# A change to a kernel

A Trainium2 kernel in Tile. Each change is traced through the code before it is run; then its result is given, and at the end why.

## The inputs

From the reference program:

~~~python
D_MODEL = 2048
BATCH = 1
SEQ = 256
DEPTH = 1
CHUNK = 64
Q_BLOCK = 128
ROPE_THETA = 500000.0
EPS = 1e-6
NEG_INF = -1e30
N_BRANCHES = 2
MLA_HEADS = 8
MLA_NOPE = 128
MLA_ROPE = 64
MLA_V = 128
MLA_Q_RANK = 512
MLA_KV_RANK = 256
DSA_HEADS = 8
DSA_KV_HEADS = 2
DSA_GROUP = DSA_HEADS // DSA_KV_HEADS
DSA_HEAD_DIM = 128
DSA_ROT = DSA_HEAD_DIM // 4
IDX_HEADS = 16
IDX_DIM = 64
IDX_ROT = IDX_DIM // 4
DSA_TOPK_MAX = 256
PEER_HEADS = 8
PEER_N_KEYS = 128
PEER_N_EXPERTS = PEER_N_KEYS * PEER_N_KEYS
PEER_KEY_DIM = 128
PEER_TOPK = 16
PEER_TOKEN_BLOCK = 128
IN_SIZES = (
    MLA_Q_RANK,
    MLA_KV_RANK,
    MLA_ROPE,
    DSA_HEADS * DSA_HEAD_DIM,
    DSA_KV_HEADS * DSA_HEAD_DIM,
    DSA_KV_HEADS * DSA_HEAD_DIM,
    IDX_HEADS * IDX_DIM,
    IDX_DIM,
    IDX_HEADS,
    N_BRANCHES * D_MODEL,
)
IN_WIDTH = sum(IN_SIZES)
D_MIX = D_MODEL
MLSTM_WIDTH = D_MIX // 2
MLSTM_HEADS = 4
MLSTM_HEAD_DIM = MLSTM_WIDTH // MLSTM_HEADS
MLSTM_CHUNK = 128
CONV_WIDTH = 4
def setup_inputs(seed=0):
    out = dict(first_inputs(seed))
    for name, value in second_inputs(seed + 1).items():
        if name != "x":
            out[name + "_2"] = value
    return out
def setup_inputs(seed=0):
    import zlib
    import numpy as np
    out = dict(_drawn_inputs(seed))
    spreads = {}
    factors = {}
    for name, (base, spread) in spreads.items():
        noise = np.random.default_rng([zlib.crc32(name.encode()), seed]).standard_normal(out[name].shape)
        drawn = base * np.exp(spread * noise) if base else spread * noise
        out[name] = __import__('jax').numpy.asarray(drawn.astype(out[name].dtype))
    for name, factor in factors.items():
        out[name] = (out[name] * factor).astype(out[name].dtype)
    return out
~~~

## The kernel

This version passes the check below. Parts that the changes do not touch are left out, as marked.

~~~python
from contextlib import ExitStack
import numpy as np
import concourse.bass as bass
import concourse.tile as tile
from concourse import mybir
dt = mybir.dt
F32, F32R, F16, U32, I32 = dt.float32, dt.float32r, dt.float16, dt.uint32, dt.int32
AF = mybir.ActivationFunctionType
OP = mybir.AluOpType
AX = mybir.AxisListType
P = 128
T = 256
TB = 2
D = 2048
KD = D // P
EPS = 1e-6
LOW = -3.0e38
SOON = 800
class Halves:
    def __init__(self, tiles, h):
        self.tiles, self.h = tiles, h
    def __getitem__(self, at):
        i, a = divmod(at[1].start, self.h)
        return self.tiles[i][at[0], a:a + at[1].stop - at[1].start]
class Ctx:
    def __init__(self, ctx, tc):
        self.tc, self.nc = tc, tc.nc
        nc = self.nc
        pool = lambda name, bufs, **kw: ctx.enter_context(tc.tile_pool(name=name, bufs=bufs, **kw))
        self.const = pool("const", 1)
# ... lines 31 to 36 stand in the diff
        nc.gpsimd.memset(self.pad3.tile([P, 112], F32, name="pad"), 0.0)
        self.ps = pool("psum", 2, space=bass.MemoryType.PSUM)
        it = self.const.tile([P, P], F32, name="iota_f")
        nc.gpsimd.iota(it, pattern=[[1, P]], base=0, channel_multiplier=-1,
                       allow_small_or_imprecise_dtypes=True)
        self.diff = it
        self.ident = self.const.tile([P, P], F32, name="ident")
        nc.vector.tensor_scalar(self.ident, it, 0.0, None, op0=OP.is_equal)
        self.iota = self.const.tile([P, P], F16, name="iota_h")
        nc.gpsimd.iota(self.iota, pattern=[[1, P]], base=0, channel_multiplier=0,
                       allow_small_or_imprecise_dtypes=True)
        self.half_pi = self.const.tile([P, 1], F32, name="half_pi")
        nc.vector.memset(self.half_pi, float(np.pi / 2))
        self.x = self.state.tile([P, TB, D], F32, name="x")
        self.sq = self.small.tile([P, TB, 4], F32, name="x_sq")
        self.sq2 = self.small.tile([P, TB, 4], F32, name="x_sq2")
        self.twice, self.first, self.normed, self.done, self.fused = False, {}, {}, set(), {}
# ... lines 54 to 58 left out
        self.lo = [None, None]
# ... lines 60 to 66 left out
    def load_x(self, src, tb):
        for c in range(4):
            cc = slice(c * 512, (c + 1) * 512)
            self.nc.sync.dma_start(self.x[:, tb, cc], src[tb * P:(tb + 1) * P, cc])
            self.square(self.x[:, tb, cc], self.sq[:, tb, c:c + 1])
    def square(self, src, dst):
        junk = self.ps.tile([P, 512], F32, name="ps_u", bufs=2)
        self.nc.scalar.activation(junk, src, AF.Square, accum_out=dst)
    def add_x(self, tb, c, ps, last=True):
        xx = self.x[:, tb, c * 512:(c + 1) * 512]
        self.nc.vector.tensor_tensor(xx, xx, ps, op=OP.add)
        if last:
            self.square(xx, self.sq[:, tb, c:c + 1])
    def sum_sq(self, tb, sq):
        ss = self.small.tile([P, 1], F32, name="ss", bufs=4)
        self.nc.vector.tensor_reduce(ss, sq[:, tb], AX.X, OP.add)
        return ss
    def gain(self, g, pool, tag, bufs):
        gb = pool.tile([P, D], F32, name="gain", tag=tag, bufs=bufs)
        self.nc.gpsimd.dma_start(gb, bass.AP(tensor=g.tensor, offset=g.offset, ap=[[0, P], [1, D]]))
        return gb
    def normed_cols(self, tb, c):
        if tb not in self.normed:
            self.normed[tb] = self.wp.tile([P, D], F32, name="normed", tag="big", bufs=2)
        return self.normed[tb][:, c * 512:(c + 1) * 512]
    def ahead(self, eng, tb, c, gb):
        cc = slice(c * 512, (c + 1) * 512)
        eng.tensor_tensor(self.normed_cols(tb, c), self.x[:, tb, cc], gb[:, cc], op=OP.mult)
        self.done.add((tb, c))
    def norm_begin(self, tb):
        v = self.nc.vector
        ss = self.sum_sq(tb, self.sq)
        if self.twice:
            s2 = self.sum_sq(tb, self.sq2)
            e = self.small.tile([P, 1], F32, name="rs_e", bufs=2)
            v.tensor_scalar(e, ss, EPS / D, EPS * EPS, op0=OP.mult, op1=OP.add)
            rs = self.rsqrt(s2, 1.0 / D, e)
            self.first[tb] = ss
        else:
            rs = self.rsqrt(ss, 1.0 / D)
        for c in range(4):
# ... lines 108 to 111 left out
            elif (tb, c) not in self.done:
                v.tensor_scalar(n, self.x[:, tb, cc], rs, None, op0=OP.mult)
            elif c % 2:
                self.nc.scalar.activation(n, n, AF.Copy, scale=rs)
            else:
                v.tensor_scalar(n, n, rs, None, op0=OP.mult)
            self.done.discard((tb, c))
    def step(self, n):
        self.credit = min(self.credit, 0.0) + n
        idle = 0
        while self.credit > 0 and idle < len(self.bg):
            lane = self.bg.pop(0)
            try:
                with self.behind(self.lo[0]), self.behind(self.lo[1]):
# ... lines 126 to 131 left out
    def pin(self, lane):
        while True:
            while self.hold:
                yield 0
            with self.behind(self.lo[0]), self.behind(self.lo[1]):
# ... lines 137 to 139 left out
            yield took
    def lane(self):
        chain = []
        def run():
            while True:
                while not chain:
                    yield 0
                x = chain.pop(0)
                if x is None:
                    return
                yield from x
        self.bg.append(run())
        return chain
    def drain(self):
        while self.bg:
            self.credit = 0.0
# ... lines 156 to 170 stand in the diff
            nc.scalar.copy(hi[i], raw[i])
        for i in range(2):
            m = max(0, min(h, (2 - i) * h - pool))
            if m < h:
                self.lo[1] = nc.gpsimd.tensor_tensor(lo[i][:, m:], raw[i][:, m:], hi[i][:, m:].bitcast(F32), op=OP.subtract)
            if m:
                self.lo[0] = nc.vector.tensor_tensor(lo[i][:, :m], raw[i][:, :m], hi[i][:, :m].bitcast(F32), op=OP.subtract)
        return Halves(hi, h), Halves(lo, h)
    def products(self, items, left, half=None):
        def mm(out, w, h, start, stop):
            a, b = (w, h) if left else (h, w)
            self.last_mm = self.nc.tensor.matmul(out, lhsT=a, rhs=b, start=start, stop=stop)
        for i, (out, w, h, start, stop) in enumerate(items):
            mm(out, w[0], h[0], start, False)
            mm(out, w[0], h[1], False, False)
            if half and 4 * i >= 3 * len(items):
                half()
# ... lines 188 to 193 stand in the diff
        self.products([(ps[tb], (cut(wh, j), cut(wl, j)), (hh[:, k, tt(tb)], hl[:, k, tt(tb)]), k == first, k == last)
                       for j, k in enumerate(ks) for tb in tbs], False, half)
    def lead_products(self, ps, tiles, hh, hl, kg, n):
        for tb in range(TB):
            for i, (wh, wl) in enumerate(tiles):
                self.row_products(ps, wh, wl, hh, hl, range(i * kg, (i + 1) * kg), n, (tb,))
    def lead_cols(self, src, hh, hl, dst):
        tiles = [self.weights(src[i], pool=(2048, 1024)[i]) for i in range(2)]
        ps = [self.ps.tile([P, T], F32, name="ps_u", bufs=2) for _ in range(TB)]
        self.lead_products(ps, tiles, hh, hl, 8, T)
        pt = self.ps.tile([P, 2, T], F32, name="ps_g", bufs=2)
        for tb in range(TB):
            r = self.two.tile([P, T], F32, name="lead", tag="two_a", bufs=2)
            self.nc.scalar.copy(r, ps[tb])
            for i in range(2):
                self.nc.tensor.transpose(pt[:, i, tb * P:(tb + 1) * P], r[:, i * P:(i + 1) * P], self.ident)
        for i in range(2):
            dst(i, pt[:, i])
    def split(self, hi, lo, src):
        self.nc.scalar.copy(hi, src)
        return self.nc.vector.tensor_tensor(lo, src, hi.bitcast(F32), op=OP.subtract)
    def rstd(self, src, n, name):
        nc = self.nc
        junk = self.ps.tile([P, 512], F32, name="ps_u", bufs=2)
        ss = self.small.tile([P, 1], F32, name=name, tag="rs", bufs=2)
        nc.scalar.activation(junk[:, :n], src, AF.Square, accum_out=ss)
# ... lines 220 to 226 stand in the diff
        v.tensor_scalar(m, m, -0.5, None, op0=OP.mult)
        for _ in range(3):
            v.scalar_tensor_tensor(q, r, m, r, op0=OP.mult, op1=OP.mult)
            self.last = v.scalar_tensor_tensor(r, q, 1.5, r, op0=OP.add, op1=OP.mult)
# ... lines 231 to 241 stand in the diff
                for c in range(4):
                    ps = self.ps.tile([P, 4, P], F32, name="ps_v", bufs=4)
                    for j in range(4):
                        self.nc.tensor.transpose(ps[:, j], n[:, (4 * c + j) * P:(4 * c + j + 1) * P], self.ident)
                    kk = slice(4 * c, 4 * c + 4)
                    split = self.split(hh[:, kk, tt], hl[:, kk, tt], ps)
        if self.twice:
            def scale():
                for tb in range(TB):
                    with self.behind(split):
                        r = self.rsqrt(self.first[tb], 1.0 / D)
                    for c in range(4):
                        o = self.x[:, tb, c * 512:(c + 1) * 512]
                        with self.behind(split):
                            self.nc.vector.tensor_scalar(o, o, r, None, op0=OP.mult)
                        yield 0.4
            self.bg.append(scale())
            self.twice = False
        return hh, hl
# ... lines 261 to 268 stand in the diff
GS = 2.0 ** 15
def peer(K, wq, keys, u, v, g_out, g_next=None, dst=None, later=None):
    nc, ctx = K.nc, ExitStack()
    nq = wq.shape[0]
    split_heads = nq == NH
# ... lines 274 to 284 stand in the diff
    idx = rp.tile([P, TB, 2 * NH, SEL], U32, name="idx")
    def top16(vals, idx, s):
        nc.vector.max(vals[:, 0:8], s)
        nc.vector.max_index(idx[:, 0:8], vals[:, 0:8], s)
        nc.vector.match_replace(s, vals[:, 0:8], s, LOW)
        nc.vector.max(vals[:, 8:16], s)
        nc.vector.max_index(idx[:, 8:16], vals[:, 8:16], s)
    def first_tops(S, hp):
        for tb in range(TB):
            top16(vals[:, tb, hp], idx[:, tb, hp], S[:, tb])
            yield 1.0
    def cols(ps, w):
        K.products([(ps, [p[:, k * P:(k + 1) * P] for p in w], (hh[:, k], hl[:, k]), k == 0, k == KD - 1)
                    for k in range(KD)], True)
    chain = K.lane()
    def scores(q, qt):
        halves = 2 if split_heads else 1
        sp = [K.ps.tile([P, TB, P], F32, name="ps_g", bufs=2) for _ in range(halves)]
# ... lines 303 to 306 left out
                    nc.tensor.matmul(sp[h][:, tb], lhsT=qt[h * 64:(h + 1) * 64, tt],
                                     rhs=kt[h * 64:(h + 1) * 64, q], start=True, stop=True)
            else:
                nc.tensor.matmul(sp[0][:, tb], lhsT=qt[:, tt], rhs=kt[:, q % 2], start=True, stop=True)
        for h in range(halves):
            S = rp.tile([P, TB, P], F32, name="scores", bufs=2)
            nc.scalar.copy(S, sp[h])
            chain.append(first_tops(S, halves * q + h))
    def query(q, ps):
        qt = rp.tile([P, T], F32, name="qT", bufs=2)
        nc.scalar.copy(qt, ps)
        scores(q, qt)
    K.lead_cols(wq, hh, hl, query)
    K.step(3.0 if split_heads else 2.0)
    for q in range(2, nq):
        w = K.weights(wq[q], pool=QP)
        ps = K.ps.tile([P, T], F32, name="ps_u", bufs=2)
# ... lines 324 to 329 stand in the diff
    def routing(tb):
        v3, i3 = vals[:, tb], idx[:, tb]
        idf = i3.bitcast(F32)
        nc.vector.tensor_copy(idf, i3)
        v4 = v3.rearrange("p (h two) k -> p h two k", two=2)
        i4 = idf.rearrange("p (h two) k -> p h two k", two=2)
        cand = K.wp.tile([P, NH, NC], F32, name="cand", tag="big", bufs=2)
        o = 0
        for a0, n, m in RECTS:
            B = [P, NH, n, m]
            nc.vector.tensor_tensor(cand[:, :, o:o + n * m].rearrange("p h (a b) -> p h a b", a=n),
                                    v4[:, :, 0, a0:a0 + n, None].to_broadcast(B),
                                    v4[:, :, 1, None, 0:m].to_broadcast(B), op=OP.add)
            o += n * m
        yield 1.1
        tv = rp.tile([P, NH, SEL], F32, name="tv")
        ti = rp.tile([P, NH, SEL], U32, name="ti")
        for h in range(NH):
            top16(tv[:, h], ti[:, h], cand[:, h])
            yield 0.7
        new = lambda name, d=F32: rp.tile([P, NH, SEL], d, name=name)
        dif = new("dif")
        nc.vector.tensor_tensor(dif, tv, tv[:, :, 0:1].to_broadcast([P, NH, SEL]), op=OP.subtract)
        nc.scalar.activation(dif, dif, AF.Exp)
        p_, m1, ms, m3 = new("pos"), new("m1"), new("ms"), new("m3")
        pu, su, au = tv.bitcast(U32), ti, ms.bitcast(U32)
# ... lines 356 to 370 left out
        sm = rp.tile([P, NH], F32, name="sm")
        v.tensor_reduce(sm, dif, AX.X, OP.add)
        v.reciprocal(sm, sm)
        G = dif
# ... lines 375 to 377 left out
        for half, pf in enumerate((p_, m1)):
            oh = K.wp.tile([P, NH, SEL, SEL], F32, name="oh", tag="big", bufs=2)
# ... lines 380 to 386 left out
        idx2 = rp.tile([P, 2, HK], F32, name="idx2")
# ... lines 388 to 390 left out
        ps = K.ps.tile([P, 4, P], F32, name="ps_g", bufs=2)
# ... lines 392 to 395 left out
        nc.scalar.copy(i1T[:, tt], ps[:, 0])
        nc.scalar.copy(i2T[:, tt], ps[:, 1])
        nc.scalar.activation(gh[:, tt], ps[:, 2], AF.Copy, scale=GS)
        v.scalar_tensor_tensor(gl[:, tt], ps[:, 2], GS, gh[:, tt], op0=OP.mult, op1=OP.subtract)
        ready[tb] = True
        yield 0.5
    NJ = 64
    TG = 8
    st = {}
    def gates(r, on_pool):
        def prepare(t0):
            oh1 = K.two.tile([P, TG, P], F16, name="oh1", tag="two_a", bufs=2)
            for t in range(TG):
                e = nc.gpsimd if t < on_pool else nc.vector
                one = e.tensor_scalar(oh1[:, t], K.iota, i1T[:, t0 + t:t0 + t + 1], None, op0=OP.is_equal)
                if t < on_pool:
                    K.lo[1] = one
            oh2 = rp.tile([P, TG, NJ], F16, name="oh2", bufs=2)
            b2 = lambda a: a[:, t0:t0 + TG, None].to_broadcast([P, TG, NJ])
            nc.vector.tensor_tensor(oh2, K.iota[:, None, r * NJ:(r + 1) * NJ].to_broadcast([P, TG, NJ]),
                                    b2(i2T), op=OP.is_equal)
# ... lines 417 to 423 stand in the diff
            for t in range(TG):
                nc.tensor.matmul(ps[:, t], lhsT=oh1[:, t], rhs=rh[:, t], start=True, stop=False)
                nc.tensor.matmul(ps[:, t], lhsT=oh1[:, t], rhs=rl[:, t], start=False, stop=True)
            for q in range(4):
                nd = min(max(st["done"] - 16 * q, 0), 16)
                src = lambda a, b: ps[:, :, 16 * q + a:16 * q + b].rearrange("p t j -> p j t")
                dst = lambda a, b: st["A"][q][:, a:b, t0:t0 + TG]
                if nd:
                    nc.vector.scalar_tensor_tensor(dst(0, nd), src(0, nd), 1.0 / GS, dst(0, nd),
                                                   op0=OP.mult, op1=OP.mult)
                if nd < 16:
                    nc.scalar.activation(dst(nd, 16), src(nd, 16), AF.Copy, scale=1.0 / GS)
            st["groups"] = t0 // TG + 1
        last = None
        for t0 in range(0, T, TG):
            while not ready[t0 // P]:
                if last:
                    use(*last)
# ... lines 442 to 448 stand in the diff
            last = (t0,) + new
        use(*last)
        yield 0.9
    chain += [routing(0), routing(1), None]
    for r in range(2):
        st.update(done=0, groups=0, A=[rp.tile([P, 16, T], F32, name="acts", tag="acts", bufs=4) for _ in range(4)])
# ... lines 455 to 475 stand in the diff
        if later is not None:
            K.bg.append(K.pin(later(rp)))
            later = None
        K.hold = False
        end = r == 1
        ext = {}
        for dh in range(2):
            acc = [[K.ps.tile([P, 512], F32, name="ps_v", bufs=4) for _ in range(2)] for _ in range(TB)]
            def tile_v(jp):
                a = st["A"][jp // 8][:, (2 * jp) % 16:(2 * jp) % 16 + 2]
                ch = K.two.tile([P, 2, T], F32R, name="coef_hi", tag="two_a", bufs=2)
                cl = K.two.tile([P, 2, T], F32R, name="coef_lo", tag="two_b", bufs=2)
                K.split(ch, cl, a)
                wh, wl = K.weights(v[dh, r * NJ // 2 + jp])
                def mm(tbs, cs):
                    at = lambda jj, c: slice(jj * 1024 + c * 512, jj * 1024 + (c + 1) * 512)
                    tt = lambda tb: slice(tb * P, (tb + 1) * P)
                    K.products([(acc[tb][c], (wh[:, at(jj, c)], wl[:, at(jj, c)]), (ch[:, jj, tt(tb)], cl[:, jj, tt(tb)]),
                                 jp == 0 and jj == 0, jp == NJ // 2 - 1 and jj == 1)
                                for jj in range(2) for tb in tbs for c in cs], False)
# ... lines 496 to 508 left out
            def first_half():
                ext["g"] = K.gain(g_out, rp, "acts", 4)
                if dst is None:
                    ext["g2"] = K.gain(g_next, rp, "acts", 4)
                    ext["sum"] = rp.tile([P, TB, 1024], F32, name="sum", tag="acts", bufs=4)
# ... lines 514 to 523 left out
            for jp in range(NJ // 2 - tail):
                tile_v(jp)(range(TB), range(2))
                K.step(2.0)
                if pair and jp == 25:
# ... lines 528 to 531 left out
            mms = [tile_v(jp) for jp in range(NJ // 2 - tail, NJ // 2)]
            K.last = None
            for tb in range(TB):
                after = K.last_mm if pair and tb else None
# ... lines 536 to 545 left out
                if pair and dst is not None:
                    rs = K.rsqrt(K.sum_sq(tb, K.sq), 1.0 / D)
                    for c in (2, 0, 3, 1):
                        cc = slice(c * 512, (c + 1) * 512)
                        o = K.x[:, tb, cc]
                        if c < 2:
                            nc.scalar.activation(o, o, AF.Copy, scale=rs)
# ... lines 553 to 560 left out
def two_pi_parts(scale, n=4):
    from fractions import Fraction
    pi2 = Fraction(628318530717958647692528676655900576839433879875021, 10 ** 50)
    rest, parts = pi2 * Fraction(scale), []
    for _ in range(n):
# ... lines 566 to 574 left out
def reduce_angle(K, r, n, scales=TWO_PI_SCALES):
# ... lines 576 to 583 left out
def mix1(K, I):
# ... lines 585 to 588 left out
    ps_g = lambda shape: K.ps.tile(shape, F32, name="ps_g", bufs=2)
    ps_u = lambda shape: K.ps.tile(shape, F32, name="ps_u", bufs=2)
    ps_v = lambda shape: K.ps.tile(shape, F32, name="ps_v", bufs=4)
    nc.gpsimd.memset(wt([P, 8], "pad", 1), 0.0)
    grow = b8([P, D], "gain_row")[0:1]
# ... lines 594 to 596 left out
    gb = b8([P, D], "gain")
# ... lines 598 to 601 left out
    K.fine = 2
    tiles = []
    for tb in range(TB):
        K.load_x(I["x"], tb)
        if tb == 0:
            for c in range(4):
                cc = slice(c * 512, (c + 1) * 512)
                ps = ps_v([P, 512])
                nc.tensor.matmul(ps, lhsT=ones, rhs=grow[:, cc], start=True, stop=True)
                if c < 2:
                    nc.vector.tensor_tensor(K.normed_cols(0, c), K.x[:, 0, cc], ps, op=OP.mult)
                    K.done.add((0, c))
                else:
                    K.fused[0, c] = ps
                nc.scalar.copy(gb[:, cc], ps)
        tiles.append(K.weights(I["in_cq"][tb], pool=1024))
# ... lines 618 to 622 left out
    hh, hl = K.norm_T()
# ... lines 624 to 626 left out
    posi = K.two.tile([NF, T], I32, name="posi", tag="two_a", bufs=2)
    pap = I["positions"]
    nc.gpsimd.dma_start(posi, bass.AP(tensor=pap.tensor, offset=pap.offset, ap=[[0, NF], [1, T]]))
    gq = K.two.tile([P, 512], F32, name="gq", tag="two_b", bufs=2)
    nc.gpsimd.dma_start(gq, bass.AP(tensor=I["mla_q_norm_g"].tensor, offset=I["mla_q_norm_g"].offset, ap=[[0, P], [1, 512]]))
    gkv = K.two.tile([P, 256], F32, name="gkv", tag="two_b", bufs=2)
    nc.gpsimd.dma_start(gkv, bass.AP(tensor=I["mla_kv_norm_g"].tensor, offset=I["mla_kv_norm_g"].offset, ap=[[0, P], [1, 256]]))
    fsel = K.wp.tile([NF, 2, 3, P], F32, name="rope_sel", tag="big", bufs=2)
# ... lines 635 to 637 left out
    def tables():
        buf = K.wp.tile([NF, 4, T], F32, name="angles", tag="big", bufs=2)
# ... lines 640 to 645 left out
        nc.scalar.activation(c, n, AF.Sin, bias=K.half_pi[0:NF], scale=-1.0)
        yield 2
        for kind in range(3):
            ps = ps_g([P, 2, T])
            for k, src in enumerate((c, s)):
                nc.tensor.matmul(ps[:, k], lhsT=fsel[:, k, kind], rhs=src, start=True, stop=True)
            nc.scalar.copy(cosF[:, kind], ps[:, 0])
            nc.scalar.copy(sinF[:, kind], ps[:, 1])
            yield 1
    def rows(src, n, kg, step=2):
        ps = [(ps_g if tiles else ps_v)([P, 512]) for _ in range(TB)]
        if tiles:
            K.lead_products([p[:, :n] for p in ps], tiles, hh, hl, kg, n)
        for i in range(len(tiles), KD // kg):
            wh, wl = K.weights(src[i], kg * n)
            K.row_products([p[:, :n] for p in ps], wh, wl, hh, hl, range(i * kg, (i + 1) * kg), n)
# ... lines 662 to 666 left out
    def cols(out, w, off, nk, bh, bl):
        K.products([(out, [p[:, off + k * P:off + (k + 1) * P] for p in w], (bh[:, k], bl[:, k]), k == 0, k == nk - 1)
                    for k in range(nk)], True)
    def norm_rows(ps, n, g, dst):
        nk = n // P
        nms = []
        for tb in range(TB):
            r = K.rstd(ps[tb][:, :n], n, "rs")
            nm = K.two.tile([P, 512], F32, name="normed", tag="two_a", bufs=2)[:, :n]
            nc.vector.scalar_tensor_tensor(nm, ps[tb][:, :n], r, g, op0=OP.mult, op1=OP.mult)
            nms.append(nm)
        def rest():
            for tb, nm in enumerate(nms):
                pt = ps_g([P, 4, P])
                for i in range(nk):
                    nc.tensor.transpose(pt[:, i], nm[:, i * P:(i + 1) * P], K.ident)
                K.split(dst[:, 0, :, tb * P:(tb + 1) * P], dst[:, 1, :, tb * P:(tb + 1) * P], pt[:, :nk])
        K.defer(rest)
    def rope(dst, ps, kinds):
        raw = K.two.tile([P, T], F32, name="rope_raw", tag="two_a", bufs=2)
        nc.scalar.copy(raw, ps)
        m = wt([P, T], "rope_m", 3, tag="one")
        n = 64 if kinds == (1,) else P
        for a in range(0, n, 32):
            kind = kinds[a * len(kinds) // P]
            b = slice(a ^ 32, (a ^ 32) + 32)
            nc.vector.tensor_tensor(m[a:a + 32], raw[b], sinF[b, kind], op=OP.mult)
        for i, kind in enumerate(kinds):
            r = slice(i * P // len(kinds), (i + 1) * P // len(kinds))
            nc.gpsimd.tensor_tensor(dst[r], raw[r], cosF[r, kind], op=OP.mult)
# ... lines 697 to 703 left out
    ps = rows(I["in_kv"], 272, 4, 3)
    norm_rows(ps, 256, gkv, ckvT)
    for tb in range(TB):
        nc.scalar.activation(iw[:, tb], ps[tb][:, 256:272], AF.Copy, scale=0.25)
    ps = rows(I["in_dv"], 256, 8)
    for tb in range(TB):
        nc.scalar.copy(dv[:, tb], ps[tb][:, :256])
# ... lines 711 to 716 left out
    def in_t(i):
        w = K.weights(I["in_t"][i])
        ps = ps_u([P, T])
        cols(ps, w, 0, KD, hh, hl)
        K.flush()
        return ps
    both = K.two.tile([P, T], F32, name="k_both", tag="two_a", bufs=2)
    rope(both, in_t(0), (0, 2))
    for dst, src in ((kpe, 0), (kix, 64)):
        for i in range(2):
            for a in range(0, 64, 32):
                nc.scalar.copy(dst[64 * i + a:64 * i + a + 32, i], both[src + a:src + a + 32])
    qn = b8([P, 8, T], "q_nope")
    qp = K.wp.tile([P, 4, T], F32, name="q_pe", tag="big", bufs=2)
    for i in range(3):
        w = K.weights(I["uq"][i])
        for c in range(4):
            ps = ps_u([P, T])
            cols(ps, w, c * 512, 4, cqT[:, 0], cqT[:, 1])
            K.flush()
            if i < 2:
                nc.scalar.copy(qn[:, i * 4 + c], ps)
# ... lines 739 to 741 left out
    w = K.weights(I["uk"])
    for c in range(8):
        ps = ps_u([P, T])
        cols(ps, w, c * 256, 2, ckvT[:, 0], ckvT[:, 1])
        K.flush()
        nc.scalar.copy(kn[:, c], ps)
    va = b8([P, TB, 1024], "v_mla")
    w = K.weights(I["uv"])
    for tb in range(TB):
        tt = slice(tb * P, (tb + 1) * P)
        for c in range(2):
            ps = ps_v([P, 512])
            K.products([(ps, [p[:, k * 1024 + c * 512:k * 1024 + (c + 1) * 512] for p in w],
                         (ckvT[:, 0, k, tt], ckvT[:, 1, k, tt]), k == 0, k == 1) for k in range(2)], False)
            nc.scalar.copy(va[:, tb, c * 512:(c + 1) * 512], ps)
    def attention(dst, scores, V, scale, bias):
        for hp in range(4):
            pT = wt([P, 2, TB, T], "probsT", 1, tag="four")
            for tb in range(TB):
                n = (tb + 1) * P
                S = ps_v([P, 2, T])
# ... lines 763 to 765 left out
                e = K.two.tile([P, 2, T], F32, name="probs", tag="two_b", bufs=2)
                if bias is None:
                    m64 = S[:, :, n - 64:n]
                    nc.vector.tensor_tensor(m64, m64, mask[:, 0, None, 64:P].to_broadcast([P, 2, 64]), op=OP.add)
                    src = S
                else:
                    src = wt([P, 2, T], "biased", 1)
                    nc.vector.tensor_tensor(src[:, :, :n], S[:, :, :n],
                                            bias[:, tb, None, :n].to_broadcast([P, 2, n]), op=OP.add)
                mx = wt([P, 2], "mx")
                nc.vector.tensor_reduce(mx, src[:, :, :n], AX.X, OP.max)
                nc.vector.tensor_scalar(mx, mx, -scale, None, op0=OP.mult)
                yield 1
                sm = wt([P, 2], "sm")
                for h in range(2):
                    nc.scalar.activation(e[:, h, :n], src[:, h, :n], AF.Exp, bias=mx[:, h:h + 1], scale=scale,
# ... lines 782 to 786 left out
                tp = ps_v([P, 2, TB, P])
# ... lines 788 to 790 left out
                nc.scalar.copy(pT[:, :, :tb + 1, tb * P:(tb + 1) * P], tp[:, :, :tb + 1])
                yield 1
            o = ps_v([P, 2, T])
# ... lines 794 to 798 left out
            nc.scalar.copy(dst[:, 2 * hp:2 * hp + 2], o)
# ... lines 800 to 808 left out
    iq = K.wp.tile([P, 8, T], F32, name="iq", tag="big", bufs=2)
# ... lines 810 to 816 left out
    def indexer():
        for tb in range(TB):
            n = (tb + 1) * P
            acc = wt([P, T], "index", 1)[:, :n]
            for h in range(16):
                ps = ps_v([P, T])
                nc.tensor.matmul(ps[:, :n], lhsT=iq[:, h // 2, tb * P:(tb + 1) * P], rhs=kix[:, h % 2, :n],
                                 start=True, stop=True)
                rl = wt([P, T], "relu", 3, tag="one")
                nc.scalar.activation(rl[:, :n], ps[:, :n], AF.Relu, scale=0.125)
                nc.vector.scalar_tensor_tensor(acc, rl[:, :n], iw[:, tb, h:h + 1],
# ... lines 828 to 850 left out
    mg = wt([P, KD, T], "merged", 1)
    def gate(i, dst):
        w = K.weights(I["in_gates"][i])
        ps = ps_u([P, T])
        cols(ps, w, 0, KD, hh, hl)
        nc.scalar.activation(dst, ps, AF.Sigmoid)
    for i in range(KD):
# ... lines 858 to 861 left out
    for src in (oa, ob):
        hi, lo = b8([P, 8, T], "o_hi", F32R), b8([P, 8, T], "o_lo", F32R)
        K.split(hi, lo, src)
        oT.append((hi, lo))
    for i in range(KD):
        g1 = wt([P, T], "gate1", 3, tag="one")
        gate(KD + i, g1)
        w = K.weights(I["w_ab"][i])
        ps = ps_v([P, 2, T])
        for b in range(2):
            cols(ps[:, b], w, b * 1024, 8, *oT[b])
# ... lines 873 to 876 left out
    mh, ml = K.hT(0)
# ... lines 878 to 881 left out
def out_proj(K, src, hh, hl, gb, order=(0, 1, 2, 3), groups=((0,), (1,), (2,), (3,)), ready=None):
    nc = K.nc
    for group in groups:
        end = group[-1] == 3
        bank = lambda j: dict(name="ps_v", bufs=4) if j < 2 else dict(name="ps_u", bufs=2)
        ps = {c: [K.ps.tile([P, 512], F32, **bank(j)) for _ in range(TB)] for j, c in enumerate(group)}
        def tile_o(c, i):
            wh, wl = K.weights(src[c * 4 + i])
            def mm(*tbs):
                K.row_products(ps[c], wh, wl, hh, hl, range(4 * i, 4 * i + 4), 512, tbs, 4 * order[0], 4 * order[-1] + 3)
# ... lines 892 to 899 left out
        for c, i in seq[:len(seq) - pair]:
            if ready and c == 0:
                ready(i)
# ... lines 903 to 943 left out
def s5_prepare(K, I, dram):
    return lambda rp: _s5_prepare(K, I, dram, rp)
def _s5_prepare(K, I, dram, rp):
    nc, v, g = K.nc, K.nc.vector, K.nc.gpsimd
    prm = K.wp.tile([P, 64, NB], F32, name="s5_prm", tag="big", bufs=2)
    slot = iter(range(64))
    new = lambda n=1: (lambda s: prm[:, s[0]:s[0] + n] if n > 1 else prm[:, s[0]])([next(slot) for _ in range(n)])
    lr, li, dt_ = new(), new(), new()
    g.dma_start(prm[:, 0:3], I["s5_lam"])
    t, x, th, ar, ai, den, fr, fi = (new() for _ in range(8))
    iscr = new().bitcast(I32)
    mag, c, s = (new() for _ in range(3))
    first = new(16)
    pw = [(first[:, 2 * k], first[:, 2 * k + 1]) for k in range(8)]
    A, G = [(new(4), new(4)) for _ in range(2)]
# ... lines 959 to 967 left out
    nc.scalar.activation(c, t, AF.Sin, bias=K.half_pi, scale=-1.0)
    at = lambda z, k: (z[0][:, k], z[1][:, k])
    v.tensor_tensor(A[0][:, 0], mag, c, op=OP.mult)
    v.tensor_tensor(A[1][:, 0], mag, s, op=OP.mult)
    ai = A[1][:, 0]
    v.tensor_scalar(ar, A[0][:, 0], 1.0, None, op0=OP.subtract)
# ... lines 974 to 978 left out
    fr, fi = at(G, CH - 1)
# ... lines 980 to 998 left out
    for k in range(1, CH):
        yield from cmul(at(A, k), at(A, (k - 1) // 2), at(A, k // 2))
        yield from cmul(at(G, CH - 1 - k), (fr, fi), at(A, k - 1))
# ... lines 1002 to 1007 left out
    for k in range(1, 8):
        (a, b), (a2, b2) = pw[k - 1], pw[k]
# ... lines 1010 to 1012 left out
        v.scalar_tensor_tensor(b2, a, 2.0, b, op0=OP.mult, op1=OP.mult)
        yield 1.8
        v.tensor_tensor(t, a2, a2, op=OP.mult)
        v.tensor_tensor(x, b2, b2, op=OP.mult)
# ... lines 1017 to 1020 left out
        v.tensor_tensor(b2, b2, t, op=OP.mult)
        yield 1.3
    W = K.wp.tile([P, 2, 1024], F32, name="s5_work", tag="big", bufs=2)
# ... lines 1024 to 1038 left out
    for i in range(8):
# ... lines 1040 to 1045 left out
        for part, k, op in ((0, 1, OP.subtract), (1, 0, OP.add)):
            g.tensor_tensor(tab[:, part], big(part), fine(0), op=OP.mult)
            g.tensor_tensor(tm, big(k), fine(1), op=OP.mult)
            g.tensor_tensor(tab[:, part], tab[:, part], tm, op=op)
        dk = rp.tile([P, 4, CN], F32, name="s5_decay", tag="scores", bufs=2)
# ... lines 1051 to 1056 left out
    def expand(e, i, out, a, z, tmp, conj):
        B = [P, 4, CH, 32]
        tm = tmp.rearrange("p (b k r) -> p b k r", b=4, k=CH)
        aa = lambda part: a[:, :, part, None, :].to_broadcast(B)
        zz = lambda part: z[part][:, :, 4 * i:4 * i + 4].rearrange("p k b -> p b k")[:, :, :, None].to_broadcast(B)
        for part, op in ((0, OP.add if conj else OP.subtract), (1, OP.subtract if conj else OP.add)):
            e.tensor_tensor(out[:, :, part], aa(0), zz(part), op=OP.mult)
            yield 0.9
            e.tensor_tensor(tm, aa(1), zz(1 - part), op=OP.mult)
            yield 0.9
            e.tensor_tensor(out[:, :, part], out[:, :, part], tm, op=op)
# ... lines 1068 to 1071 left out
    def inputs(i):
        bc = rp.tile([P, 2, 4, 2, 32], F32, name="s5_bc", tag=("vals", "idx")[i % 2])
        g.dma_start(bc, I["s5_bc"][i])
        dg = rp.tile([P, 4, 32], F32, name="s5_dg", tag="scores", bufs=2)
        g.dma_start(dg, I["s5_dg"][i])
        return bc, dg
    ahead = inputs(0)
    yield 1
    for i in range(8):
        bc, dg = ahead
        yield from expand(v, i, w1, bc[:, 0], G, spare, True)
        for _ in expand(g, i, w2, bc[:, 1], A, spare2, False):
            pass
        yield 1
        pt = K.ps.tile([P, 4, P], F32, name="ps_g", bufs=2)
        for k in range(4):
            nc.tensor.transpose(pt[:, k], flat[:, k], K.ident)
        kc = K.ps.tile([P, 4, 32], F32, name="ps_g", bufs=2)
        for q in range(4):
            for part in range(2):
                nc.tensor.matmul(kc[:, q], lhsT=flat[:, 2 * q + part], rhs=bc[:, 1, q, part],
# ... lines 1093 to 1099 stand in the diff
            nc.tensor.transpose(pt[:, k], flat[:, 4 + k], K.ident)
        yield 1
        nc.scalar.copy(flat[:, 4:8], pt)
        g.dma_start(dram["w2"][i], W[:, 1])
        if i < 7:
            ahead = inputs(i + 1)
        yield 1
        g.dma_start(dram["w1"][i], flat.rearrange("p n f -> p (n f)"))
        g.dma_start(dram["kc"][i], ks.rearrange("p q o -> p (q o)"))
    dram["done"] = True
def s5_dram(K, ctx):
    dp = ctx.enter_context(K.tc.tile_pool(name="s5_dram", bufs=1, space=bass.MemoryType.DRAM))
    tile = lambda name, *shape: dp.tile(list(shape), F32, name="s5_" + name)
    return dict(w1=tile("w1", 8, P, 1024), w2=tile("w2", 8, P, 1024), kc=tile("kc", 8, P, P), tab=tile("tab", 8, P, 768),
                u=tile("u", 8, P, T), y=tile("y", 2, P, T), done=False)
def mix2(K, I, dram):
# ... lines 1116 to 1119 left out
    ps_g = lambda shape: K.ps.tile(shape, F32, name="ps_g", bufs=2)
    ps_u = lambda shape: K.ps.tile(shape, F32, name="ps_u", bufs=2)
    ps_v = lambda shape: K.ps.tile(shape, F32, name="ps_v", bufs=4)
    while not dram["done"]:
        K.credit = 0.0
        K.step(1)
    hh, hl = K.norm_T()
    def load(shape, name, src, tag=None):
        t = wt(shape, name, tag=tag) if tag != "big" else K.wp.tile(shape, F32, name=name, tag="big", bufs=2)
        nc.gpsimd.dma_start(t, src)
        return t
    w1 = K.wp.tile([P, 2, 4, 2, P], F32, name="s5_w1", tag="big", bufs=2)
    w2 = K.wp.tile([P, 2, 4, 2, P], F32, name="s5_w2", tag="big", bufs=2)
    in_q, in_k = wt([P, 2048], "s5_q", tag="qT"), wt([P, 2048], "s5_k", tag="kT")
# ... lines 1134 to 1146 left out
    v.tensor_scalar(maskT, K.diff, 0.0, NEG, op0=OP.is_lt, op1=OP.mult)
    def in_cols(src):
        w = K.weights(src, pool=CP)
        ps = ps_u([P, T])
        items = [(ps, [p[:, k * P:(k + 1) * P] for p in w], (hh[:, k], hl[:, k]), k == 0, k == KD - 1) for k in range(KD)]
# ... lines 1152 to 1155 left out
    have = dict(u=0, ys=0)
# ... lines 1157 to 1170 left out
    def s5_in(i):
        px = X[i] = ps_v([P, 2, 4, CN])
        for q in range(4):
            for part in range(2):
                pe.matmul(px[:, part, q], lhsT=w1[:, i % 2, q, part], rhs=us[i % 5][:, q], start=True, stop=True)
    def s5_scan(i):
# ... lines 1177 to 1181 left out
        xt = K.two.tile([P, 2, T], F32, name="s5_xt", tag="two_a", bufs=2)
        v.tensor_tensor(xt[:, 0], m1[:, 0], m2[:, 1], op=OP.subtract)
        v.tensor_tensor(xt[:, 1], m2[:, 0], m1[:, 1], op=OP.add)
        st = wt([P, 2, T], "m1", 2)
        for part in range(2):
            v.tensor_tensor_scan(st[:, part], tab[:, 2], xt[:, part], 0.0, op0=OP.mult, op1=OP.add)
        m3 = wt([P, 2, T], "m2", 2)
        m4 = K.two.tile([P, 2, T], F32, name="s5_m4", tag="two_a", bufs=2)
        g.tensor_tensor(m3, st, cb, op=OP.mult)
        v.tensor_tensor(m4, st, sb, op=OP.mult)
        s = S[i] = K.two.tile([P, 2, 4, CN], F32, name="s5_s", tag="two_b", bufs=2)
# ... lines 1193 to 1195 left out
    def s5_y(i):
        s, j = S.pop(i), i % 5
        Y = ps_v([P, 4, CN])
        for q in range(4):
            pe.matmul(Y[:, q], lhsT=kt[j][:, q].rearrange("p s o -> p (s o)"), rhs=us[j][:, q], start=True, stop=False)
            for part in range(2):
                pe.matmul(Y[:, q, 1:], lhsT=w2[i % 3][:, q, part], rhs=s[:, part, q, 0:CN - 1], start=False, stop=part == 1)
        yy = wt([P, T], "s5y", 2)
        act.activation(yy, Y.rearrange("p q t -> p (q t)"), AF.Gelu)
# ... lines 1205 to 1211 left out
    def s5_glu(i):
        ab = ps_g([P, 2, T])
        for part in range(2):
            pe.matmul(ab[:, part], lhsT=glu[:, i, part], rhs=yT[:, i % 2], start=True, stop=True)
# ... lines 1216 to 1242 left out
    def u_in(i, ps):
        act.copy(uT[:, i].rearrange("p (s c) -> p s c", s=CH), steps(ps))
# ... lines 1245 to 1249 left out
    K.lead_cols(I["in2_u"], hh, hl, u_in)
# ... lines 1251 to 1258 left out
    for c in range(3):
        ps = [ps_u([P, 512]) for _ in range(TB)]
        for i in range(4):
            wh, wl = K.weights(I["in2_v"][c * 4 + i], 4 * 344, pool=VP)
            K.row_products([p[:, :344] for p in ps], wh, wl, hh, hl, range(4 * i, 4 * i + 4), 344, half=lambda: K.step(SS))
            K.step(SS)
        for tb in range(TB):
            a = c * 344
            while a < min((c + 1) * 344, 1024):
                h, o = divmod(a, 256)
                n = min(256 - o, (c + 1) * 344 - a)
                act.copy(va[:, tb, h, o:o + n], ps[tb][:, a - c * 344:a - c * 344 + n])
# ... lines 1271 to 1273 left out
    def gates():
# ... lines 1275 to 1277 left out
        ps = ps_g([4, 2, T])
# ... lines 1279 to 1281 left out
        act.copy(li, ps[:, 0])
        act.copy(x, ps[:, 1])
# ... lines 1284 to 1325 left out
        act.copy(col[:, 0:2], pc[:, 0:2])
        act.activation(col[:, 2:4], pc[:, 2:4], AF.Exp)
        act.copy(col[:, 4], pc[:, 4])
        R.update(nm=x, sint=sint, col=col)
# ... lines 1330 to 1332 left out
    def conv(dst, ps, i):
        y = wt([P, T], "conv_y", 2, tag="s5y")
        act.activation(y, ps, AF.Copy, scale=cw[:, i, 3:4])
# ... lines 1336 to 1339 left out
    def head(h):
# ... lines 1341 to 1347 left out
        pe.matmul(nb[:, 0:T], lhsT=sel[:, h], rhs=R["nm"], start=True, stop=True)
        pe.matmul(nb[:, T:T + P], lhsT=sel[:, h], rhs=R["sint"], start=True, stop=True)
        qs = wt([P, 2, P], "qs", 2, tag="m1")
        v.scalar_tensor_tensor(qs, qT[:, 2 * h:2 * h + 2, P:T], 1.0 / 16,
# ... lines 1352 to 1358 left out
        for i in range(2):
            pc = ps_g([P, 257])
            pe.matmul(pc, lhsT=kw[:, i], rhs=va[:, 0, h], start=True, stop=True)
            act.copy(C0[:, i], pc)
        st = ps_g([P, 2, P])
        for c in range(2):
            cc = slice(c * P, (c + 1) * P)
            for i in range(2):
                pe.matmul(st[:, c], lhsT=kT[:, 2 * h + i, cc], rhs=qT[:, 2 * h + i, cc], start=i == 0, stop=i == 1)
        v.scalar_tensor_tensor(W, st, 1.0 / 16, W, op0=OP.mult, op1=OP.mult)
# ... lines 1369 to 1384 left out
        for num, den in zip(nums, dens):
            hn = wt([P, T], "hn", 2, tag="s5sg")
            ss = wt([P, 1], "ss", 2)
            act.activation(hn, num[:, 0:256], AF.Square, scale=den, accum_out=ss)
# ... lines 1389 to 1391 left out
        for num, den, hn, ss in zip(nums, dens, hns, sss):
            r = K.rsqrt(ss, 1.0 / 256)
            v.tensor_tensor(den, den, r, op=OP.mult)
            act.activation(hn, num[:, 0:256], AF.Copy, scale=den)
# ... lines 1396 to 1404 left out
    ready = dict(h=0)
    def heads():
        for h in range(MH):
            while ready["h"] <= h:
# ... lines 1409 to 1421 left out
        K.credit = 0.0
        K.step(1)
    qT, kT = wt([P, 8, T], "qT"), wt([P, 8, T], "kT")
    for h in range(MH):
        for i in range(4):
            dst = (qT if i < 2 else kT)[:, 2 * h + i % 2]
            conv(dst, in_cols(I["in2_qk"][4 * h + i]), 4 * h + i)
            K.step(SQ)
        ready["h"] = h + 1
    ch, cl = K.hT(0)
    def before(i):
# ... lines 1433 to 1435 left out
        src, k = (ys, 8) if i >= 2 else (so, 0)
        K.split(ch[:, 4 * i:4 * i + 4], cl[:, 4 * i:4 * i + 4], src[:, 4 * i - k:4 * i - k + 4])
    K.drain()
    out_proj(K, I["w_out_2"], ch, cl, K.gain(I["norm2_g"], mp, "qT", 1), (2, 3, 0, 1), ((0, 1, 2), (3,)), before)
# ... lines 1440 to 1498 left out
def layout2(a):
# ... lines 1500 to 1512 left out
    st = lambda x: x.reshape(32, 128).T
    o["s5_lam"] = np.ascontiguousarray(np.stack([st(get("s5_lambda_re_2")), st(get("s5_lambda_im_2")),
                                                 st(np.repeat(get("s5_log_dt_2")[:, None], 64, 1))], 1))
    bc = np.zeros((2, 64, 2, 32, 2, 2, 16), np.float32)
    for part, n in enumerate(("re", "im")):
        b, c = get(f"s5_b_{n}_2").reshape(32, 2, 64, 16), get(f"s5_c_{n}_2").reshape(32, 2, 16, 64)
        for g in range(2):
            bc[g, :, 0, :, part, g] = b[:, g].transpose(1, 0, 2)
            bc[g, :, 1, :, part, g] = c[:, g].transpose(2, 0, 1)
# ... lines 1522 to 1527 left out
    gl = np.zeros((8, 16, 8, 2, 8, 16), np.float32)
    for g in range(8):
        gl[g, :, :, :, g, :] = x[:, g].transpose(1, 0, 2, 3)
    o["s5_glu"] = gl.reshape(128, 8, 2, 128)
# ... lines 1532 to 1558 left out
        K = Ctx(ctx, tc)
# ... lines 1560 to 1565 left out
def kernel(**inputs):
# ... lines 1567 to 1570 left out
    I = {n: nc.dram_tensor("in_" + n, a.shape, dt.from_np(a.dtype), kind="ExternalInput").ap() for n, a in arrays.items()}
    out = nc.dram_tensor("out", (T, D), F32, kind="ExternalOutput").ap()
# ... lines 1573 to 1575 left out
    return r.results[0]["out"].reshape(1, T, D)
~~~

## The check

Each version is built for the chip and then run in the instruction-level simulator with its race detector on. The run must end, and the outputs must be finite and agree with the reference within bounds. A version can fail by a data race, a semaphore race, a deadlock, NaN or inf, wrong values, a read of memory that it has not written, or a refusal by the build. The simulator fills memory that was never written with NaN and refuses most reads of bytes that still belong to an earlier tile. Tile gives a tile its slot at its first write; tiles of one tag take their slots in the order in which the code first writes them, while other ready work may be reordered; a deadlock over slots is found when the kernel is built.

## Change 1, to the kernel above

~~~diff
--- before.py
+++ after.py
@@ -31,6 +31,7 @@
         self.small = pool("small", 1)
         self.state = pool("state", 1)
         self.wp = pool("weights", 2)
+        self.ring, self.slot = self.wp.tile([P, 4 * (D // 2) + 8], F32R, name="w_lo", bufs=1), 0
         self.two = pool("pairs", 2)
         self.pad3 = pool("pad3", 1, side="right")
         self.top = pool("hT", 1, side="right")
@@ -156,15 +157,18 @@
             self.step(1)
     def behind(self, ins):
         return self.tc.issue_after(getattr(ins, "ins", ins)) if ins is not None else ExitStack()
-    def weights(self, src, n=D, pool=0):
+    def weights(self, src, n=D, pool=0, shift=8):
         with self.behind(self.last if self.fine > 0 else None):
-            return self.weights_now(src, n, pool)
-    def weights_now(self, src, n, pool):
+            return self.weights_now(src, n, pool, shift)
+    def weights_now(self, src, n, pool, shift):
         nc = self.nc
         self.fine -= 1
         h = n // 2
-        raw, hi, lo = ([self.wp.tile([P, D // 2], d, name=nm, bufs=4)[:, :h] for _ in range(2)]
-                       for nm, d in (("w_raw", F32), ("w_hi", F32R), ("w_lo", F32R)))
+        raw, hi = ([self.wp.tile([P, D // 2], d, name=nm, bufs=4)[:, :h] for _ in range(2)]
+                   for nm, d in (("w_raw", F32), ("w_hi", F32R)))
+        at = [(self.slot + i) % 4 * (D // 2) + shift for i in range(2)]
+        lo = [self.ring[:, a:a + h] for a in at]
+        self.slot += 2
         for i in range(2):
             nc.sync.dma_start(raw[i], src[:, i * h:(i + 1) * h])
         for i in range(2):
@@ -188,6 +192,12 @@
                 half = None
         for out, w, h, start, stop in items:
             mm(out, w[1], h[0], False, stop)
+    def wide_products(self, ps, w, both):
+        for k in range(KD):
+            self.nc.tensor.matmul(ps, lhsT=w[0][:, k * P:(k + 1) * P], rhs=both[:, :, k], start=k == 0, stop=k == KD - 1)
+        for k in range(KD):
+            self.last_mm = self.nc.tensor.matmul(ps[:, 1], lhsT=w[1][:, k * P:(k + 1) * P], rhs=both[:, 0, k],
+                                                 start=False, stop=k == KD - 1, skip_group_check=True)
     def row_products(self, ps, wh, wl, hh, hl, ks, n, tbs=range(TB), first=0, last=KD - 1, half=None):
         cut = lambda p, j: p[:, j * n:(j + 1) * n]
         tt = lambda tb: slice(tb * P, (tb + 1) * P)
@@ -220,7 +230,7 @@
         return self.rsqrt(ss, 1.0 / n)
     def rsqrt(self, ss, scale, eps=EPS):
         v = self.nc.vector
-        m, q, r = (self.small.tile([P, 1], F32, name=nm, bufs=3) for nm in ("rs_m", "rs_q", "rs_r"))
+        m, q, r = (self.small.tile([P, 1], F32, name=nm, bufs=n) for nm, n in (("rs_m", 2), ("rs_q", 3), ("rs_r", 3)))
         v.tensor_scalar(m, ss, scale, eps, op0=OP.mult, op1=OP.add)
         v.tensor_scalar(q.bitcast(I32), m.bitcast(I32), 1, None, op0=OP.logical_shift_right)
         v.tensor_scalar(r.bitcast(I32), q.bitcast(I32), -1.0, float(0x5f3759df), op0=OP.mult, op1=OP.add)
@@ -231,11 +241,11 @@
         return r
     def hT(self, shift=8):
         both = self.top.tile([P, 2 * KD * T + 8], F32R, name="hT")[:, shift:shift + 2 * KD * T]
-        both = both.rearrange("p (two k t) -> p two k t", two=2, k=KD)
-        return both[:, 0], both[:, 1]
-    def norm_T(self):
+        self.both = both.rearrange("p (two k t) -> p two k t", two=2, k=KD)
+        return self.both[:, 0], self.both[:, 1]
+    def norm_T(self, shift=8):
         with self.tc.high_priority(SOON):
-            hh, hl = self.hT()
+            hh, hl = self.hT(shift)
             for tb in range(TB):
                 n = self.normed.pop(tb)
                 tt = slice(tb * P, (tb + 1) * P)
@@ -261,8 +271,8 @@
 SEL = 16
 QP = 1536
 UP = 1280
-S0 = 2.8
-S1 = 2.0
+S0 = 2.4
+S1 = 1.6
 G0 = 6
 NH = 8
 HK = NH * SEL
@@ -274,11 +284,11 @@
     rp = ctx.enter_context(K.tc.tile_pool(name="route", bufs=1))
     kt = rp.tile([P, keys.shape[1], P], F32, name="keysT", tag="acts", bufs=4)
     nc.gpsimd.dma_start(kt, keys)
-    hh, hl = K.norm_T()
+    hh, hl = K.norm_T(0)
+    both = K.both
     i1T = rp.tile([P, T], F32, name="i1T")
     i2T = rp.tile([P, T], F16, name="i2T")
     gh = rp.tile([P, T], F16, name="g_hi")
-    gl = rp.tile([P, T], F16, name="g_lo")
     iota16 = rp.tile([P, SEL], F32, name="iota16")
     nc.vector.tensor_copy(iota16, K.iota[:, :SEL])
     vals = rp.tile([P, TB, 2 * NH, SEL], F32, name="vals")
@@ -324,6 +334,8 @@
         cols(ps, w)
         query(q, ps)
         K.step(3.0 if split_heads else 2.0)
+    gl = rp.tile([P, T], F32, name="g_lo", tag="qT", bufs=2)
+    part = rp.tile([P, T], F32, name="part", tag="qT", bufs=2)
     ready = [False] * TB
     RECTS = ((0, 1, 16), (1, 3, 8), (4, 4, 4), (8, 8, 2))
     NC = sum(n * m for _, n, m in RECTS)
@@ -417,7 +429,8 @@
             rh = rp.tile([P, TG, NJ], F16, name="rh", bufs=2)
             rl = rp.tile([P, TG, NJ], F16, name="rl", bufs=2)
             nc.vector.tensor_tensor(rh, oh2, b2(gh), op=OP.mult)
-            nc.vector.tensor_tensor(rl, oh2, b2(gl), op=OP.mult)
+            for t in range(TG):
+                nc.scalar.activation(rl[:, t], oh2[:, t], AF.Copy, scale=gl[:, t0 + t:t0 + t + 1])
             return oh1, rh, rl
         def use(t0, oh1, rh, rl):
             ps = K.ps.tile([P, TG, NJ], F32, name="ps_g", bufs=2)
@@ -442,7 +455,7 @@
                     last = None
                 yield 0
             new = prepare(t0)
-            yield 1.8 + 0.17 * (TG - on_pool)
+            yield 1.2 + 0.17 * (TG - on_pool)
             if last:
                 use(*last)
                 yield 0.9
@@ -455,21 +468,23 @@
         K.bg.append(gates(r, 8 if r else G0))
         K.hold = True
         for jp in range(NJ // 2):
-            ps = K.ps.tile([P, 2, T], F32, name="ps_u", bufs=2)
             for jj in range(2):
                 if jp == NJ // 2 - 1 and jj:
                     K.fine = 3
-                w = K.weights(u[r * NJ + jp * 2 + jj], pool=0 if r or ready[0] else UP)
-                cols(ps[:, jj], w)
+                ps = K.ps.tile([P, 2, T], F32, name="ps_u", bufs=2)
+                w = K.weights(u[r * NJ + jp * 2 + jj], pool=0 if r or ready[0] else UP, shift=0)
+                K.wide_products(ps, w, both)
+                nc.scalar.copy(part, ps[:, 1])
+                nc.vector.tensor_tensor(part, ps[:, 0], part, op=OP.add)
+                a = st["A"][jp // 8][:, (2 * jp) % 16 + jj]
+                tg = st["groups"] * TG
+                if tg:
+                    nc.scalar.activation(part[:, :tg], part[:, :tg], AF.Gelu)
+                    nc.vector.tensor_tensor(a[:, :tg], a[:, :tg], part[:, :tg], op=OP.mult)
+                if tg < T:
+                    nc.scalar.activation(a[:, tg:], part[:, tg:], AF.Gelu)
+                st["done"] = 2 * jp + jj + 1
                 K.step(1.5 if r else S1 if ready[1] else S0)
-            a = st["A"][jp // 8][:, (2 * jp) % 16:(2 * jp) % 16 + 2]
-            tg = st["groups"] * TG
-            if tg:
-                nc.scalar.activation(ps[:, :, :tg], ps[:, :, :tg], AF.Gelu)
-                nc.vector.tensor_tensor(a[:, :, :tg], a[:, :, :tg], ps[:, :, :tg], op=OP.mult)
-            if tg < T:
-                nc.scalar.activation(a[:, :, tg:], ps[:, :, tg:], AF.Gelu)
-            st["done"] = 2 * jp + 2
         while st["groups"] < T // TG:
             K.credit = 0.0
             K.step(1)
@@ -1093,7 +1108,7 @@
                                  start=part == 0, stop=part == 1)
         yield 1
         nc.scalar.copy(flat[:, 0:4], pt)
-        ks = rp.tile([P, 4, 32], F32, name="s5_kc", tag="qT", bufs=2)
+        ks = rp.tile([P, 4, 32], F32, name="s5_kc", tag="tv")
         v.tensor_tensor(ks, kc, dg, op=OP.add)
         pt = K.ps.tile([P, 4, P], F32, name="ps_g", bufs=2)
         for k in range(4):
~~~

### Trace

1. Hunks in order.
 - `Ctx` gains `self.ring`, [P, 4104] F32R, in pool `weights`, tag `w_lo`, bufs=1, plus `self.slot`.
 - `weights`/`weights_now` take `shift`; `lo` becomes slices of the ring; `raw` and `hi` keep four buffers.
 - New `wide_products`: 32 matmuls into one `ps` bank.
 - `rs_m` goes from 3 buffers to 2.
 - `hT` stores `self.both`; `norm_T` takes a shift, and `peer` passes 0.
 - `S0`, `S1` and one yield weight change (pacing only).
 - `gl` becomes F32 in tag `qT`; `part` is new in the same tag.
 - `rl` is made by eight ScalarE activations instead of one VectorE product.
 - The u loop handles one `jj` per PSUM tile, with `part` as staging and `st["done"]` stepped by one.
 - `s5_kc` moves from tag `qT` to tag `tv`.

2. Space. The four old `w_lo` tiles took 4 x 4096 = 16384 bytes; the ring takes 4104 x 4 = 16416, which is 32 more. `rs_m` loses one [P, 1] tile, 32 bytes after padding. `g_lo` loses its own 512 bytes. `gl` and `part` are 1024 bytes each, the size of a `qT` slot. No net growth.

3. Ring indices. Trip 1, shift 8: slot 0, starts 8 and 1032, ends 1032 and 2056. Trip 2: starts 2056 and 3080, end 4104, exactly the tile width. Trip 3 returns to 8. With shift 0 the ends are 1024, 2048, 3072, 4096. `self.slot += 2` keeps pairs (0,1) and (2,3). For `h` = 544 or 688 the stride stays 1024. No access leaves the tile, and `Halves` slices only `a` to `a + h`, all of it written by the two subtractions (`m` on VectorE, the rest on GpSimd).

4. Can a ring slot be overwritten while still wanted? Reuse of one tile is ordered by tracked RAW and WAR accesses, but a write earlier in program order than the old reader would change values. A third `weights` call before the first pair's products is needed for that. `lead_cols` holds two pairs; `mix1` holds two through `tiles.append`. The `mms` list calls `tile_v` `tail` times, and each call also takes a `coef_hi` tile with bufs=2 and two of the four `w_hi` tiles, so likely no more than two are outstanding; each call in `out_proj` takes two of the four `w_hi` tiles as well. Two pairs fit four ring slots.

5. Mixed shifts: shift-8 slot 1 covers [1032, 2056) and shift-0 slot 2 covers [2048, 3072), so eight elements overlap. Does a pending shift-8 pair meet a shift-0 write? Before the u loop, the last `w` is consumed by `cols(ps, w)`, then `query` and a step. Inside, `K.wide_products(ps, w, both)` follows its `K.weights(..., shift=0)` at once. After r's loop, the first shift-8 load is `tile_v`, with every u product already traced; at r=1 the v products of r=0 are traced before the first u load. The background bodies that are printed (`routing`, `gates` and `_s5_prepare` among them) call no `weights`. The overlap becomes only a WAR wait behind earlier matmuls.

6. `wide_products` shapes. `both[:, :, k]` on [P, 2, 16, 256] is [P, 2, 256], steps 4096 and 1 elements: 512 moving columns. `ps` [P, 2, T] F32 is 2048 bytes, one bank. `w[0][:, k*P:(k+1)*P]` for k=7 is half 0, 896:1024; k=8 is half 1, 0:128; k=15 ends at 1024. No slice straddles halves.

7. Accumulation. k=0 with `start` clears the bank's bits and overwrites all 512 columns; k=1..15 add. The second loop has `start=False` onto `ps[:, 1]`, whose bits were set by the first loop, so the PSUM page of the Trainium skill gives accumulation there, and says the stop flag has no effect on hardware. Does reopening a group after `stop=k == KD - 1` upset the check? `skip_group_check=True` is passed on precisely those matmuls; the behaviour of that keyword is not printed, a residual risk. Numerically `ps[:,0]` = wh·hh and `ps[:,1]` = wh·hl + wl·hh: the same three products as `products`.

8. Evacuation. `nc.scalar.copy(part, ps[:, 1])`, then VectorE adds `ps[:, 0]` and `part`: one PSUM input, as that page requires. ScalarE and VectorE touch the same bank, but the add needs `part` from the copy, so the dependency orders them. The next tile in that bank waits on both readers. Both SBUF inputs of the `a * part` product start at partition 0, so no quadrant mismatch arises.

9. `part` is one tile for all 128 trips: copy, add, Gelu, multiply, then the next copy. Each overwrite follows a tracked read. It costs overlap, not order.

10. The gate protocol. Trip 0 of r=0: `tg` = 0, so `a[:, 0:]` gets Gelu and `done` = 1, then `step`. A group run now has `nd` = 1 for q=0: row 0 is multiplied, rows 1..15 receive bare gates. Trip 1 with `groups` = 1: `tg` = 8, columns 0..7 multiply the stored gate, 8..255 are written fresh. Middle, jp=8 jj=0: `st["A"][1][:, 0]`, `done` = 17, so q=1 has `nd` = 1. Last, jp=31 jj=1: row 15 of A[3], `done` = 64. Could a step fall between reading `groups` and setting `done`? The only `K.step` comes after `st["done"]`, and `wide_products` has no `half`. Each (j, t) gets one gate and one Gelu; none is read before written.

11. `gl` and `part` in `qT`. Both are created after the last `query`, so the two slots come from the last `qt` tiles, whose readers are the score matmuls already traced. `part` may be first written ahead of `gl`; each takes one freed slot, and neither needs the other released. A third `qT` tile in `rp` would wait for a slot until the last access to `gl` or `part`; the printed one, `s5_kc`, was moved to `tv`. Hidden lines of `_s5_prepare` could hold another, but nothing printed does.

12. `s5_kc` in `tv`: [P, 4, 32] F32 is 512 bytes, equal to `tv`'s [P, 8, 16], bufs=1. `later` is added after the `while st["groups"] < T // TG` drain, and gates wait on `ready` for both blocks, so both `routing` bodies, the only users of `tv`, are traced. ks(i+1) waits for the DMA into `dram["kc"][i]`, issued earlier in the generator and depending on nothing from i+1. No cycle.

13. `rl`: `scale=gl[:, t0+t:t0+t+1]` is an F32 [P, 1] operand, legal for ScalarE; one-hot times `gl` rounded to F16 equals the former F16 product. `gl` is written before `ready[tb] = True`, and `prepare` runs after it. All 64 columns of all eight `rl` rows are written.

14. `rs_m` with two buffers: `m` is used only by VectorE inside one `rsqrt`, so a third call waits on operations earlier in that stream. `K.both` is captured right after `norm_T(0)`; `mix2`'s later `K.hT(0)` cannot change the local `both`. `hT(0)` fits the tile, which keeps eight spare elements.

15. Weighing. No certain fault was found. The riskiest new access is the ring with two shifts; the immediate `K.wide_products(ps, w, both)` after each shift-0 load closes it. What remains is the check's view of accumulation after a stop, addressed by `skip_group_check=True`, and unseen uses of `qT`. The forecast is a pass.

Verdict before the run: it passes the check (chance of passing: 82 in 100).

### Result

The version passed the check.

## Why change 1 passed

A near version deadlocked:

~~~text
DeadlockException: Deadlock detected!
Tile s5_dg_14820 (needed by I-14821, InstDMACopy from kernel.py::1091) is waiting for a slot of tag 'scores' of pool 'route' (bufs=2); all of that tag's slots are held by s5_dg_14358, s5_dg_14588.
Tile s5_kc_14539 (needed by I-14540, InstTensorTensor from kernel.py::1112) is waiting for a slot of tag 'qT' of pool 'route' (bufs=2); all of that tag's slots are held by g_lo_7376, part_7377.
Tile ps_g_14761 (needed by I-14762, InstMatmult from kernel.py::1107) is waiting for a slot of tag 'ps_g' (without tag= or offset=, a tile's tag is its name) of pool 'psum' (bufs=2); all of that tag's slots are held by ps_g_14529, ps_g_14756.
[cut]
~~~

From that version to this one:

~~~diff
--- before.py
+++ after.py
@@ -472,16 +472,16 @@
                 if jp == NJ // 2 - 1 and jj:
                     K.fine = 3
-                ps = K.ps.tile([P, 2, T], F32, **(dict(name="ps_v", bufs=4) if jj else dict(name="ps_u", bufs=2)))
+                ps = K.ps.tile([P, 2, T], F32, name="ps_u", bufs=2)
                 w = K.weights(u[r * NJ + jp * 2 + jj], pool=0 if r or ready[0] else UP, shift=0)
                 K.wide_products(ps, w, both)
                 nc.scalar.copy(part, ps[:, 1])
-                nc.vector.tensor_tensor(ps[:, 0], ps[:, 0], part, op=OP.add)
+                nc.vector.tensor_tensor(part, ps[:, 0], part, op=OP.add)
                 a = st["A"][jp // 8][:, (2 * jp) % 16 + jj]
                 tg = st["groups"] * TG
                 if tg:
-                    nc.scalar.activation(ps[:, 0, :tg], ps[:, 0, :tg], AF.Gelu)
-                    nc.vector.tensor_tensor(a[:, :tg], a[:, :tg], ps[:, 0, :tg], op=OP.mult)
+                    nc.scalar.activation(part[:, :tg], part[:, :tg], AF.Gelu)
+                    nc.vector.tensor_tensor(a[:, :tg], a[:, :tg], part[:, :tg], op=OP.mult)
                 if tg < T:
-                    nc.scalar.activation(a[:, tg:], ps[:, 0, tg:], AF.Gelu)
+                    nc.scalar.activation(a[:, tg:], part[:, tg:], AF.Gelu)
                 st["done"] = 2 * jp + jj + 1
                 K.step(1.5 if r else S1 if ready[1] else S0)
@@ -1109,5 +1109,5 @@
         yield 1
         nc.scalar.copy(flat[:, 0:4], pt)
-        ks = rp.tile([P, 4, 32], F32, name="s5_kc", tag="qT", bufs=2)
+        ks = rp.tile([P, 4, 32], F32, name="s5_kc", tag="tv")
         v.tensor_tensor(ks, kc, dg, op=OP.add)
         pt = K.ps.tile([P, 4, P], F32, name="ps_g", bufs=2)
~~~

The easiest place to break was tag `qT` of pool `route`. The change puts `gl` and `part` there, with `bufs=2`, so they take both slots. Both outlive `routing`: `prepare` reads `gl` in each group of both `r` passes, and every u trip rewrites `part`, up to the last of r=1. The background lane `K.pin(later(rp))` starts after the r=0 drain and allocates `s5_kc` from the same pool. What keeps it right is `ks = rp.tile([P, 4, 32], F32, name="s5_kc", tag="tv")`: `tv` is a one-slot tag whose user, `routing`, has finished for both blocks by then.

The near version left `s5_kc` in `qT`. Its message says so: `s5_kc_14539` waits for tag `qT`, "held by g_lo_7376, part_7377". The waits on `scores` and `ps_g` are likely consequences: later `s5_dg` and `ps_g` tiles queue behind the `v.tensor_tensor(ks, kc, dg, op=OP.add)` that would release `dg` and `kc`. The rest of the cycle is cut from the message; likely the r=1 gate groups, which still read `gl` in `prepare` and take `ps_g` tiles in `use`, wait in turn for the held `ps_g` slots.

The rule, a tile holds its slot until its last access and a third tile of a two-slot tag waits, comes from the message and the code. The other hunk puts both `jj` tiles in `ps_u` and moves the sum and its Gelu from PSUM to `part`; the printed part of the message does not mention `ps_u` or `ps_v`.

On a chip. No chip run of this version is shown, and a pass in the simulator leaves that open.

The trace in hindsight. The forecast was right. Steps 11 and 12 decided it: two slots of `qT` taken by `gl` and `part`, `s5_kc` moved to `tv`, 512 bytes in each case, `routing` already traced.

Step 2's "No net growth" holds: its own figures give 32 more for the ring, 32 less for `rs_m` and 512 less for `g_lo`, so the total falls by 512 bytes per partition.

Step 4 leaned on left-out lines for `tail` and for `out_proj`, and step 11 on unseen lines of `_s5_prepare`. The pass settles for the checker the doubt over `skip_group_check=True` and over further `qT` users.

To carry over. When a change parks long-lived tiles in a shared tag, count them against `bufs` and list every later tile of that tag in the same pool, background generators included; if the long-lived tiles fill it, each later user waits until their last access, and where that can close a cycle, raise `bufs` or move the user to another tag, such as one whose tiles are already finished.
